# Transformer block: gated FFNs, convolution, gated linear attention, gated projection

A Trainium2 kernel in Tile, and a series of changes to it. Each change is traced through the code, then its result is given.

The kernel keeps the residual rows in eight `hT` tiles and runs two gated FFNs, a mixing stage and a final gated projection over 512 tokens. Most fp32 matmuls on weights are done as three F32R products of high and low halves; most FFN units use a Strassen-like form (`m1` to `m7`) over halves of the token and feature axes. Weights stream through six-slot tags `raw`, `wh` and `wl`, most activations live in the 20 two-half tiles of tag `A`, and sums build up in PSUM banks. The `Ordered` wrappers chain instructions of an engine while `in_order(True)` holds; in most of the last stage the `pe`, `dve` and `act` chains are off and single edges are added by `behind`. Most other ordering comes from the dependencies tracked on tiles and from slot reuse.

## The inputs

The reference program's inputs, by name, type and shape:

~~~text
x: float32 [1, 512, 1024]
p: float32 [1, 1, 512, 256]
ffn1_norm: float32 [1, 1024]
ffn1_w_in: float32 [1, 1024, 5632]
ffn1_w_out: float32 [1, 2816, 1024]
mix_norm: float32 [1, 1024]
w_in: float32 [1, 1024, 2576]
conv_w: float32 [1, 31, 512]
conv_b: float32 [1, 512]
conv_ln_g: float32 [1, 512]
conv_ln_b: float32 [1, 512]
gate_w_up: float32 [1, 16, 256]
gate_b: float32 [1, 256]
gla_norm: float32 [1, 512]
w_out: float32 [1, 1024, 1024]
ffn2_norm: float32 [1, 1024]
ffn2_w_in: float32 [1, 1024, 5632]
ffn2_w_out: float32 [1, 2816, 1024]
ple_norm: float32 [1, 1024]
ple_w_gate: float32 [1, 1024, 1024]
ple_w_proj: float32 [1, 256, 1024]
final_norm: float32 [1024]
~~~

## The kernel

This version passes the check below. Parts that the changes do not touch are left out, as marked.

~~~python
from contextlib import ExitStack
import concourse.bass as bass
import concourse.tile as tile
from concourse import mybir
from concourse.masks import make_identity
from concourse._compat import with_exitstack
F32 = mybir.dt.float32
F32R = mybir.dt.float32r
I32 = mybir.dt.int32
AF = mybir.ActivationFunctionType
ALU = mybir.AluOpType
PSUM = bass.MemoryType.PSUM
P = 128
SEQ = 512
D = 1024
DC = D // P
DFF = 2816
D_CONV = 512
WIDTH = 31
PAD = WIDTH - 1
HK = 64
HV = 128
CH = 64
NCH = SEQ // CH
TB = SEQ // P
RANK = 16
D_PLE = 256
EPS = 1e-6
HALF = SEQ // 2
CUTS = ((0, 4), (4, 8), (8, 12), (12, 16), (16, 22))
class Ordered:
    def __init__(self, tc, engine):
        self.tc, self.engine, self.on, self.last, self.latest = tc, engine, False, None, None
# ... lines 34 to 44 left out
    def behind(self, inst, first):
        self.tc.add_manual_dep(inst.ins, first.ins.name,
                               mybir.DependencyInfo(mybir.DependencyClass.NoSync, mybir.DependencyReason.DATA),
                               reason="order")
@with_exitstack
def block_kernel(ctx: ExitStack, tc: tile.TileContext, a: dict, out: bass.AP):
    nc = tc.nc
    pe, dve, act, pool = (Ordered(tc, e) for e in (nc.tensor, nc.vector, nc.scalar, nc.gpsimd))
    def in_order(on):
        for e in (pe, dve, act):
            e.on, e.last = on, None
    cp = ctx.enter_context(tc.tile_pool(name="const", bufs=1))
    big = ctx.enter_context(tc.tile_pool(name="big", bufs=1))
    wp = ctx.enter_context(tc.tile_pool(name="w", bufs=1))
    tp = ctx.enter_context(tc.tile_pool(name="tmp", bufs=2))
    pp = ctx.enter_context(tc.tile_pool(name="ps", bufs=8, space=PSUM))
    uid = [0]
    def nm(s):
        uid[0] += 1
        return f"{s}_{uid[0]}"
    NA = 20
    NCV = 4
    other = {}
    whole_of = {}
    def bt2(dt=F32R, s="a"):
        t = big.tile([P, 2, SEQ], dt, tag="A", bufs=NA, name=nm(s))
        hi, lo = t[:, 0], t[:, 1]
        whole_of[id(hi)] = hi, t
        return hi, lo
    def bt(dt=F32, s="a"):
        if dt not in other:
            t, other[dt] = bt2(dt, s)
            return t
        return other.pop(dt)
    def cvt(dt=F32, s="cv"):
        return big.tile([P, SEQ], dt, tag="CV", bufs=NCV, name=nm(s))
    def tmp(s, w=SEQ, dt=F32, bufs=2):
        return tp.tile([P, w], dt, tag=s, bufs=bufs, name=nm(s))
    wide, turn_no, narrow_only = [None, None], [0], [True]
    def region(double):
        if wide[0] != double:
            if wide[1] is not None:
                wide[1].close()
            wide[:] = double, ExitStack()
            wide.append(wide[1].enter_context(tc.tile_pool(name=nm("pw"), bufs=1, space=PSUM)))
        return wide[-1]
    def bank2():
        return region(True).tile([P, 2, SEQ], F32, tag="mm2", bufs=1, name=nm("pd"))
    def spare():
        return region(False).tile([P, SEQ], F32, tag="mm", bufs=2, name=nm("ps"))
    def bank():
        turn_no[0] += 1
        if not narrow_only[0] and turn_no[0] % 7 in (5, 6):
            return spare()
        return pp.tile([P, SEQ], F32, tag="mm", bufs=5, name=nm("ps"))
    def aux():
        return pp.tile([P, SEQ], F32, tag="aux", bufs=1, name=nm("ax"))
    zeros = cp.tile([P, P], F32, name="zeros")
    dve.memset(zeros, 0.0)
    ident = cp.tile([P, P], F32, name="ident")
    make_identity(nc, ident)
    ones = cp.tile([P, 1], F32, name="ones")
    pool.memset(ones, 1.0)
    negh = cp.tile([P, 16], F32, name="negh")
    pool.memset(negh, -0.5)
    vecs = [("ffn1_norm", 8), ("mix_norm", 8), ("ffn2_norm", 8), ("ple_norm", 8),
            ("conv_b", 4), ("conv_ln_g", 4), ("conv_ln_b", 4), ("gate_b", 2), ("gla_norm", 4)]
    nrow = sum(n for _, n in vecs) - 8
    vcols = {}
    def columns(names, n, tile_name, queue):
        row = cp.tile([n, P], F32, name=tile_name + "r")
        col = cp.tile([P, n], F32, name=tile_name)
# ... lines 117 to 122 left out
        def turn():
            ps = aux()
            pe.transpose(ps[:, 0:n], row, ident[:n, :n])
            dve.tensor_copy(col, ps[:, 0:n])
        return turn
    def vec(name, c):
        return vcols[name, c]
    warm = cp.tile([P, 1], F32, name="warm")
    act.copy(warm, ones)
    in_order(True)
    def warm_up(n, zeroed=0):
        idle = bank()
        for _ in range(zeroed):
            pe.matmul(idle[:, 0:P], zeros, zeros, start=True, stop=True)
        for _ in range(n):
            pe.transpose(idle[:, 0:P], ident, ident)
# ... lines 139 to 148 left out
    def halves(src, s):
        hi, lo = bt2(s=s)
        act.copy(hi, src)
        return hi, lo, lambda: dve.tensor_tensor(out=lo, in0=src, in1=hi.bitcast(F32), op=ALU.subtract)
# ... lines 153 to 158 left out
    def raw(nk, ncol):
        return wp.tile([P, 1024], F32, tag="raw", bufs=6, name=nm("wr"))[:, :nk * ncol].rearrange(
            "p (k c) -> p k c", k=nk)
    def fetch(r3, src, k0, nk, c0, ncol):
        nc.sync.dma_start(out=r3, in_=src[k0 * P:(k0 + nk) * P, c0:c0 + ncol].rearrange("(k p) c -> p k c", p=P))
    def load(src, k0, nk, c0, ncol):
        r3 = raw(nk, ncol)
        fetch(r3, src, k0, nk, c0, ncol)
        return r3
    def high(r3):
        nk, nc_ = r3.shape[1], r3.shape[2]
        hi = wp.tile([P, 1024], F32R, tag="wh", bufs=6, name=nm("wh"))
        lo = wp.tile([P, 1024], F32R, tag="wl", bufs=6, name=nm("wl"))
# ... lines 172 to 174 left out
        return h3, l3, r3
    def low(w, engine=dve):
        h3, l3, r3 = w
        engine.tensor_tensor(out=l3, in0=r3, in1=h3.bitcast(F32), op=ALU.subtract)
        return h3, l3
    def added(w):
        h3, l3, r3 = w
        act.mul(l3, r3, -1.0)
        pool.dma_start(out=l3.bitcast(F32), in_=r3, accum_op=ALU.add)
        return w
    def parts(r3):
        return low(high(r3))
    def mm3(ps, wh, wl, xh, xl, first, last):
        pe.matmul(ps, wh, xh, start=first, stop=False)
        pe.matmul(ps, wh, xl, start=False, stop=False)
        pe.matmul(ps, wl, xh, start=False, stop=last)
    def ahead(src, c0, ncol):
        return [[added(w) for w in high4(load(src, 0, DC, c, P))] for c in range(c0, c0 + ncol, P)]
# ... lines 193 to 199 left out
    def rows_of(w, k):
        part, kk = (w[k // 4], k % 4) if isinstance(w, list) else (w, k)
        return part[0][:, kk, :], part[1][:, kk, :]
    def zblock(w, x, mid={}):
        ps = bank()
        for k in range(DC):
# ... lines 206 to 209 left out
        return ps
    def rsqrt_mean(ss, n, w, bufs=3, between=None):
        ms = tmp("ms", 16)[:, :w]
        dve.tensor_scalar(ms, ss, 1.0 / n, EPS, ALU.mult, ALU.add)
# ... lines 214 to 247 left out
    class Norm:
        def __init__(self, engine=dve):
            self.engine = engine
            self.acc = bt(s="sqacc")
            self.n = 0
# ... lines 253 to 260 left out
        def rows(self):
            return rsqrt_mean(colsum([self.acc]), D, TB)
    def mul(ps, w, x, first, last, ks=range(4)):
        (wh, wl), k0 = w, ks[0]
        for k in ks:
            xh, xl = x[k]
            for i in range(2):
                cs = slice(i * P, (i + 1) * P)
                o = ps[:, i * HALF:(i + 1) * HALF]
                end = last and k == ks[-1] and i == 1
                pe.matmul(o, wh[:, k - k0, cs], xh, start=(first and k == ks[0] and i == 0), stop=False, skip_group_check=True)
                pe.matmul(o, wh[:, k - k0, cs], xl, start=False, stop=False, skip_group_check=True)
                pe.matmul(o, wl[:, k - k0, cs], xh, start=False, stop=end, skip_group_check=True)
    def two(t):
        return t.rearrange("p (k c) -> p k c", k=2)
    def mul2(ps, w, x, first, last):
        wh, wl = w
        for k in range(4):
            both_, xh = x[k]
            for i in range(2):
                cs = slice(i * P, (i + 1) * P)
                pe.matmul(two(ps[:, i]), wh[:, k, cs], both_, start=(first and k == 0), stop=False, skip_group_check=True)
                pe.matmul(ps[:, i, 0:HALF], wl[:, k, cs], xh, start=False, stop=last and k == 3, skip_group_check=True)
    def sub(out, x, y):
        dve.tensor_tensor(out=out, in0=x, in1=y, op=ALU.subtract)
    T_KEYS = {"t2": (1, 1), "t3": (0, 1), "t1": (0, 0), "t4": (1, 0)}
    class Right:
        def __init__(self, rows, gname):
            self.rows, self.gname = rows, gname
            self.raw, self.op = {}, {}
            for k in range(2):
                for half in range(2):
                    hs = slice(half * HALF, (half + 1) * HALF)
                    self.op[f"b{k + 1}{half + 1}"] = [tuple(t[:, hs] for t in rows[4 * k + c]) for c in range(4)]
        def pieces(self, k, jp):
            for half in range(2):
                t = self.raw[k, half, jp] = two(bt(s="xg"))
                for jj in range(2):
                    c = 4 * k + 2 * jp + jj
                    act.activation(t[:, jj], hT[c][:, half * HALF:(half + 1) * HALF], AF.Copy, scale=vec(self.gname, c))
        def sums1(self, jp):
            b11, b12 = self.raw[0, 0, jp], self.raw[0, 1, jp]
            sub(b11, b12, b11)
# ... lines 304 to 331 left out
            def go(*todo):
                return lambda *_: [f() for f in todo]
# ... lines 334 to 338 left out
    class Left:
        def __init__(self, w, f):
            self.w, self.f, self.done, self.cut = w, f, {}, {}
        def fetch(self, *names):
            for name in names:
                if not hasattr(self, name):
                    c0 = self.f * P + (DFF if name[1] == "2" else 0)
                    setattr(self, name, load(self.w, 4 * (name[2] == "2"), 4, c0, 2 * P))
        def sum(self, out, x, y, op=ALU.subtract):
            dve.tensor_tensor(out=out, in0=x, in1=y, op=op)
        def tile(self):
            return wp.tile([P, 1024], F32, tag="sm", bufs=2, name=nm("sm")).rearrange("p (k c) -> p k c", k=4)
        def part(self, name, engine=None):
            if name not in self.done:
                self.done[name] = low(self.cut.pop(name, None) or high(getattr(self, name)), engine or dve)
            return self.done[name]
        def cast(self, *names):
            for name in names:
                self.cut[name] = high(getattr(self, name))
        def add_part(self, *names):
            for name in names:
                self.done[name] = added(high(getattr(self, name)))[:2]
        def s12(self):
            if hasattr(self, "s1"):
                return
            self.s1, self.s2 = self.tile(), self.tile()
# ... lines 365 to 377 left out
    hT = [big.tile([P, SEQ], F32, tag="H", bufs=DC, name=nm("h")) for _ in range(DC)]
    hg, xps, xt, squares = [], [], {}, []
    def load_x(c, n, times=1):
        nt = TB // n
        for h in range(n):
# ... lines 383 to 389 left out
            for i in range(n):
                xt.setdefault(c + i, []).extend(tile_[:, t, i * P:(i + 1) * P] for t in range(nt))
    def turn_x(c, between=None):
        ps = bank()
        for t in range(TB):
            if between and t == 2:
                between()
            pe.transpose(ps[:, t * P:(t + 1) * P], xt[c][t], ident)
        xps.append(ps)
    def split_x(c):
        hg.append(gsplit(xps[c], vec("ffn1_norm", c), "hg"))
    def keep_x(c):
        (act.copy if c % 2 else dve.tensor_copy)(hT[c], xps[c])
# ... lines 403 to 411 left out
    wraw, wpart = [raw(2, 4 * P) for _ in range(4)], []
    def load_w(k, n, queue=None):
        for i, c0 in enumerate((0, DFF)):
            (queue or nc.sync).dma_start(
                out=wraw[k // 2][:, k % 2:k % 2 + n, i * 2 * P:(i + 1) * 2 * P],
                in_=ffn1_in[k * P:(k + n) * P, c0:c0 + 2 * P].rearrange("(k p) c -> p k c", p=P))
    def split_w(k, n, copy=act.copy, cols=1):
        if k % 2 == 0:
            wpart.append([wp.tile([P, 1024], F32R, tag=t, bufs=6, name=nm(t)).rearrange("p (k c) -> p k c", k=2)
                          for t in ("wh", "wl")])
        hi, lo = (t[:, k % 2:k % 2 + n] for t in wpart[-1])
        src = wraw[k // 2][:, k % 2:k % 2 + n]
        for i in range(cols):
            cs = slice(i * 4 * P // cols, (i + 1) * 4 * P // cols)
            copy(hi[:, :, cs], src[:, :, cs])
        dve.tensor_tensor(out=lo, in0=src, in1=hi.bitcast(F32), op=ALU.subtract)
    def take(k, between):
        wh, wl = (t[:, k % 2] for t in wpart[k // 2])
        xh, xl = hg[k]
        for i, (w, x) in enumerate(((wh, xh), (wl, xh), (wh, xl))):
            for b in (0, 2, 1, 3):
                c0 = (b // 2 + 2 * (b % 2)) * P
                pe.matmul(ps0[b], w[:, c0:c0 + P], x, start=(k == i == 0), stop=(k == DC - 1 and i == 2))
            if i == 1:
                between()
# ... lines 437 to 446 left out
    w1 = Left(ffn1_in, 2)
    w1.fetch("a11", "a12")
    made = [columns(vecs[1:], nrow, "vcol", nc.sync), bt(s="cwrow")[0:WIDTH, :],
            bt(s="gwurow")[:, 0:2 * P]]
    nc.sync.dma_start(out=made[1], in_=a["conv_w"][0])
    for i in range(P // RANK):
        nc.sync.dma_start(out=made[2][i * RANK:(i + 1) * RANK, :], in_=a["gate_w_up"][0])
    turn_x(0, turn_vec)
    warm_up(4)
    ps0 = [bank(), bank(), spare(), spare()]
    split_w(0, 1, dve.tensor_copy, 2)
    split_x(0)
    mid = []
    def rows_x():
        ss = tmp("cs", 16)[:, :TB]
        dve.tensor_reduce(out=ss, in_=ssx[:, 0:4 * len(sums)].rearrange("p (i t) -> p t i", t=TB),
                          axis=mybir.AxisListType.X, op=ALU.add)
        mid.append(rsqrt_mean(ss, D, TB, between=lambda: w1.part("a11")))
    for c in range(DC):
        nxt = {0: (1,), 1: (2, 3), 3: (4, 5), 5: (6, 7)}.get(c, ())
        take(c, lambda: [turn_x(n) for n in nxt])
        if c < 3:
            split_w(c + 1, 1)
        elif c in (3, 5):
            split_w(c + 1, 2)
        for n in nxt:
# ... lines 473 to 476 left out
        if c == 6:
            rows_x()
            w1.part("a12")
    xb = Right(hg, "ffn1_norm")
    steps = xb.steps()
    steps[0]()
    steps[1]()
    def constants():
        _, cwrow, gwurow = made
        gwu = cp.tile([P, 2 * P], F32, name="gwu")
        act.copy(gwu, gwurow)
        cw = cp.tile([P, 4 * WIDTH], F32, name="cw")
# ... lines 489 to 492 left out
        mean = cp.tile([P, P], F32, name="mean")
        pool.memset(mean, 1.0 / D_CONV)
        m1, m2 = (bt(s="m1")[:, 0:4 * CH].rearrange("p (c t) -> p c t", t=CH) for _ in range(2))
        mask = cp.tile([P, 4, CH], I32, name="mask")
# ... lines 497 to 504 left out
        nbias = cp.tile([P, 2], F32, name="nbias")
# ... lines 506 to 508 left out
    AHEAD = 4
# ... lines 510 to 526 left out
    def ffn(w_in, w_out, x, gname, given, first, rsb, hooks, plain, far={}, casts={}, adds=()):
# ... lines 528 to 535 left out
        def row(i):
            return got['rsb'][:, i * HALF:(i + 1) * HALF].unsqueeze(1).to_broadcast([P, 2, HALF])
        def times_row(src, i, name):
            o = tmp(name)
            dve.tensor_tensor(out=two(o), in0=two(src), in1=row(i), op=ALU.mult)
            return o
        def silu(g):
            s = tmp("s")
            act.activation(s, g, AF.Silu)
            return s
        def plus(ps, t, i, name):
            o = tmp(name)
            if len(ps.shape) == 3:
                dve.tensor_tensor(out=two(o), in0=ps[:, :, 0:HALF], in1=two(t), op=ALU.add)
                dve.tensor_tensor(out=two(o), in0=ps[:, :, HALF:], in1=two(o), op=ALU.add)
            else:
                dve.tensor_tensor(out=o, in0=ps, in1=t, op=ALU.add)
            dve.tensor_tensor(out=two(o), in0=two(o), in1=row(i), op=ALU.mult)
            return o
        def scaled(ps, name):
            o = tmp(name)
            dve.tensor_tensor(out=o, in0=ps, in1=got['rsb'], op=ALU.mult)
            return o
        def gated_block(p, s, u, i):
            if not hasattr(p, "m"):
                p.m = tmp("m", 2 * SEQ, bufs=1).rearrange("p (f c) -> p f c", f=2)
            dve.tensor_tensor(out=p.m[:, i], in0=u, in1=s, op=ALU.mult)
        def snap(ps, name, **kw):
            o = tmp(name, **kw)
            act.copy(o, ps)
            return o
        def gated(p, s, u, i):
            if not hasattr(p, "m"):
                p.m = tmp("m", 2 * SEQ, bufs=1).rearrange("p (f c) -> p f c", f=2)
            dve.tensor_tensor(out=p.m[:, :, i * HALF:(i + 1) * HALF], in0=two(u), in1=two(s), op=ALU.mult)
        def act_parts(p):
            c = [c for c, (f0, f1) in enumerate(CUTS) if f0 <= p.f < f1][0]
            to = cvt if c % 2 == 0 and p.f == CUTS[c][0] else bt
            p.acts = [split(p.m[:, f, :], "act", to) for f in range(2)]
        def m1(p):
            p.x = bank()
            mul(p.x, p.part("a11"), x.op["b11"], True, False)
            p.a = snap(p.x, "sq", bufs=3)
        def m2(p):
            p.y = bank()
            mul(p.y, p.part("a12"), x.op["b21"], True, True)
            def gate0():
                p.s0 = silu(plus(p.y, p.a, 0, "g1"))
            if p is pairs[start]:
                after["m7" if plain else "m5", start] = [gate0] if plain else [lambda: pairs[start + 1].cast("s1", "s3"), gate0]
                return []
            return [gate0]
        def m6(p):
            mul(p.x, p.part("s2"), x.op["t2"], False, False)
            p.u2 = snap(p.x, "u2", bufs=1)
        def m7(p):
            p.w = bank2()
            mul2(p.w, p.part("s3"), x.op["t3"], True, False)
        def m5(p):
            mul(p.x, p.part("s1"), x.op["t1"], False, False)
            p.u = plus(p.w, snap(p.x, "sq", bufs=3), 1, "u1")
        def m4(p):
            mul2(p.w, p.part("a22"), x.op["t4"], False, True)
            gated(p, p.s0, plus(p.w, p.u2, 0, "u1"), 0)
        def m3(p):
            mul(p.x, p.part("s4"), x.op["b22"], False, True)
            s = silu(times_row(p.x, 1, "g1"))
            if p is pairs[end]:
                return [lambda: gated(p, s, p.u, 1), lambda: act_parts(p)]
            after["m6", p.f // 2 + 1] = [lambda: act_parts(p)]
            return [lambda: gated(p, s, p.u, 1)]
        def plain_unit(j):
            up, i, k = j // 4, j // 2 % 2, j % 2
            def run(p):
                if not j:
                    p.g, p.s = {}, {}
                if not k:
                    p.x = bank()
                ps = p.x
                wh, wl = p.part(f"a{1 + up}{1 + k}")
# ... lines 616 to 621 left out
                    def gate():
                        p.s[i] = silu(scaled(ps, "g1"))
# ... lines 624 to 631 left out
        USES = {"m1": ("a11", m1), "m2": ("a12", m2), "m6": ("s2", m6), "m7": ("s3", m7), "m5": ("s1", m5),
                "m4": ("a22", m4), "m3": ("s4", m3)}
        def unit(kind, i):
# ... lines 635 to 645 left out
            else:
                part, run = USES[kind]
                before = []
            if kind in ("m1", "m2"):
                before.append((7, lambda: p.fetch(part)))
            elif kind == "m6":
                before += [(9, lambda: p.fetch("a21", "a22")), (6, p.s12)]
            elif kind in ("m7", "m3"):
                before.append((6, p.s3_ if kind == "m7" else p.s4_))
            if (kind, i) in casts:
                before.append((casts[kind, i], lambda: p.cast(part)))
            if part:
                make = p.add_part if (kind, i) in adds else p.part
                before.append((far.get((kind, i), AHEAD + (kind == "m5")), lambda: make(part)))
            return before, lambda: go(run)
        def second(cut):
# ... lines 662 to 666 left out
            def piece(n, g, begin, final, key=None):
                def get():
                    got[f0, n, g] = load(w_out, f0 + g * nk, nk, n * P, 2 * P)
                def make():
                    got[f0, n, g] = parts(got[f0, n, g])
                def run():
                    left = []
                    wh, wl = got.pop((f0, n, g))
                    for i in range(2):
                        if begin:
                            ps[n + i] = (spare if last and n == 4 else bank)()
                        cs = slice(i * P, (i + 1) * P)
                        for kk in range(nk):
                            k = g * nk + kk
                            f = f0 + k
                            mm3(ps[n + i], wh[:, kk, cs], wl[:, kk, cs], *pairs[f // 2].acts[f % 2],
                                k == 0, k == kn - 1)
                        if final:
                            h = hT[n + i]
                            dve.scalar_tensor_tensor(out=h, in0=ps[n + i], scalar=0.5, in1=h,
                                                     op0=ALU.mult, op1=ALU.add)
                            if last:
                                hi, lo = bt2(s="hg")
                                act.activation(hi, h, AF.Copy, scale=vec(gname, n + i))
                                left.append((h, hi, lo, vec(gname, n + i)))
                    if key:
                        hooks.get(key, lambda *_: None)()
                    if not left:
                        return []
                    def lower():
                        for h, hi, lo, g in left:
                            dve.scalar_tensor_tensor(out=lo, in0=h, scalar=g, in1=hi.bitcast(F32),
                                                     op0=ALU.mult, op1=ALU.subtract)
                            nhg.append((hi, lo))
                    lower()
                    for h, *_ in left:
                        norm.add(h)
                return [(7, get), (AHEAD, make)], run
            if not last:
                return [piece(n, 0, True, True, ("g2", f0) if n == 0 else None) for n in range(0, DC, 2)]
            return ([piece(n, 0, True, False, ("last", n)) for n in range(0, 6, 2)],
                    [piece(n, 1, False, True, ("rest", n)) for n in range(0, 6, 2)]
                    + [piece(6, 0, True, False, ("rest", 6)), piece(6, 1, False, True, ("rest", 7))])
        units, had = [], set()
        def add(kind, i):
            if 0 <= i < npair and (kind, i) not in had:
                had.add((kind, i))
                units.append(unit(kind, i))
# ... lines 715 to 760 left out
    w_ahead = []
    def sums_hooks(x, names, at):
        h = {}
        for name, key in zip(names, at):
            h[key] = lambda *_, name=name: x.split(name)
        return h
# ... lines 767 to 774 left out
    FAR = {("h5", 1): 3, ("m1", 2): 3}
    CASTS = {("h5", 1): 4, ("m1", 2): 4}
    ADDS = {("h4", 1), ("m2", 2)}
# ... lines 778 to 781 left out
    C_Q, C_K = 2 * D_CONV, 2 * D_CONV + 256
    C_V, C_R, C_G = C_K + 256, C_K + 768, C_K + 1280
    in_order(True)
    def pair(c0):
        return [load(w_in, 0, DC, c0 + i * P, P) for i in range(2)]
# ... lines 787 to 813 left out
    def glu_value(ps):
        a1 = tmp("u1")
        dve.tensor_tensor(out=a1, in0=ps, in1=rsb, op=ALU.mult)
        return a1
    def glu_out(a1, sg):
        g = bt(s="glu")
        dve.tensor_tensor(out=g, in0=a1, in1=sg, op=ALU.mult)
        glu.append(g)
        conv.append(conv_steps(len(glu) - 1))
# ... lines 823 to 911 left out
    def end_decay(j):
# ... lines 913 to 917 left out
        dc = cp.tile([P, NCH], F32, name=nm("decay"))
        dve.tensor_copy(dc, epos[j].rearrange("p (c t) -> p c t", t=CH)[:, :, CH - 1])
        decay.append(dc)
    def q_out(j, ps):
        for lst, e in ((qneg, eneg), (qdec, epos)):
            t = bt(s="q")
            dve.tensor_tensor(out=t, in0=ps, in1=e[j], op=ALU.mult)
            lst.append(t)
    def k_out(j, ps):
        for lst, e in ((kdec, edec), (kneg, eneg), (kpos, epos)):
            t = bt(s="k")
            dve.tensor_tensor(out=t, in0=ps, in1=e[j], op=ALU.mult)
            lst.append(t)
# ... lines 931 to 953 left out
    taps(2)
    def tokblock(w, t, mid={}):
        ps = bank()
        ts = slice(t * P, (t + 1) * P)
# ... lines 958 to 1016 left out
    def out_of(t, h):
        c = 2 * (t % 2) + h // 2
        return ops[2 * (t // 2) + h % 2][:, c * HV:(c + 1) * HV]
    def outputs(t2):
        ops.extend([bank(), bank()])
        for t in (2 * t2, 2 * t2 + 1):
# ... lines 1023 to 1038 left out
    def chain(cs):
        for c in cs:
            for j in range(2):
                state(j, c)
# ... lines 1043 to 1075 left out
    def oload(n):
        for i in range(n, n + 2):
            raw_o[i] = load(a["w_out"][0], 0, DC, i * P, P)
    def ohigh(n):
        return (high4 if n in (4, 5) else high)(raw_o[n])
    mix = [None] * 8
    half = [None] * 8
    def part(ps, w, ks, first, last, mid={}):
        for k in ks:
            if k in mid:
# ... lines 1086 to 1089 left out
            pe.matmul(ps, wh, xl, start=False, stop=(last and k == ks[-1]))
    def first_part(n, w, mid={}):
        ps = bank()
        part(ps, w, range(4, 8), True, False, mid)
        half[n] = (w, ps)
# ... lines 1095 to 1179 left out
    def ln_sums():
        lln.append(rsqrt_mean(colsum([sqs[0]]), D_CONV, TB))
    def ln_out():
        rln = spread(lln[0], copy=False)
        for c in range(5):
            if c < 4:
                t, (hi, lo) = bt(s="yc"), bt2(s="yc")
                dve.tensor_tensor(out=t, in0=acc[c], in1=rln, op=ALU.mult)
                for y in (hi, t):
# ... lines 1189 to 1191 left out
            if c:
                hi, lo = mix[c - 1]
                dve.tensor_tensor(out=lo, in0=yc[c - 1], in1=hi.bitcast(F32), op=ALU.subtract)
        low(wo[7])
    first_part(3, wo[3], {6: ln_sums})
    first_part(6, wo[6], {6: ln_out})
    norm = Norm()
    nhg, later, squares = [], [], []
    def wout_h(n, ps):
        h = hT[n]
        dve.tensor_tensor(out=h, in0=ps, in1=h, op=ALU.add)
        g, (hi, lo) = vec("ffn2_norm", n), bt2(s="hg")
        act.activation(hi, h, AF.Copy, scale=g)
        sq = norm.acc if n == 0 else bt(s="sq")
        act.activation(sq, h, AF.Square)
        squares.append(sq)
        flush()
        def lower():
            dve.scalar_tensor_tensor(out=lo, in0=h, scalar=g, in1=hi.bitcast(F32), op0=ALU.mult, op1=ALU.subtract)
            nhg.append((hi, lo))
        later.append(lower)
    def flush():
        for f in later:
            f()
        later.clear()
    w0.part("a11")
    w0.part("a12")
    for k in range(4):
        for n in range(3):
            w, ps = half[n]
            wh, wl = rows_of(w, k)
            pe.matmul(ps, wh, mix[k][0], start=False, stop=False)
            pe.matmul(ps, wl, mix[k][0], start=False, stop=False)
        for n in range(3):
            pe.matmul(half[n][1], rows_of(half[n][0], k)[0], mix[k][1], start=False, stop=(k == 3))
    pT = []
    def turn_p(k):
        ps = aux()
        for t in range(TB):
            pe.transpose(ps[:, t * P:(t + 1) * P], ptok[t][:, k * P:(k + 1) * P], ident)
        hi, lo = bt2(s="pT")
        act.copy(hi, ps)
        dve.tensor_tensor(out=lo, in0=ps, in1=hi.bitcast(F32), op=ALU.subtract)
        pT.append((hi, lo))
    for n in range(7):
        if n > 2:
            part(half[n][1], half[n][0], range(0, 4), False, True)
        wout_h(n, half[n][1])
        if n in (3, 4):
            w0.add_part(("a21", "a22")[n - 3])
    first_part(7, wo[7])
    part(half[7][1], half[7][0], range(0, 4), False, True)
    wout_h(7, half[7][1])
    flush()
    for sq in squares[1:]:
        dve.tensor_tensor(out=norm.acc, in0=norm.acc, in1=sq, op=ALU.add)
    hg = nhg
    narrow_only[0] = True
    def plain_block(p, up, i, mid={}):
        ps = (spare if i else bank)()
        cs = slice(i * P, (i + 1) * P)
        for k in range(DC):
            if k in mid:
                mid[k]()
            wh, wl = p.part(f"a{1 + up}{1 + k // 4}")
            mm3(ps, wh[:, k % 4, cs], wl[:, k % 4, cs], *hg[k], k == 0, k == DC - 1)
        return ps
    mid = []
    xb = Right(hg, "ffn2_norm")
    steps = xb.steps()
    steps[0]()
    w1.fetch("a21", "a22")
    w2 = wf[2]
    w2.fetch("a11", "a12")
    g0 = plain_block(w0, 0, 0)
    steps[1]()
    steps[2]()
    u0 = plain_block(w0, 1, 0, {4: lambda: mid.append(norm.rows())})
    steps[3]()
    w1.add_part("a11", "a12")
    steps[4]()
    w1.s12()
    g1_ = plain_block(w0, 0, 1, {1: lambda: mid.append(spread(mid[0]))})
    xb.split("t2", "t3")
    w2.add_part("a11")
    w1.add_part("a22")
    w1.part("s2")
    w1.s3_()
    u1_ = plain_block(w0, 1, 1)
    xb.split("t1")
    w1.part("s3")
# ... lines 1283 to 1287 left out
    def narrow(tag, bufs, s_):
        return wp.tile([P, 1024], F32, tag=tag, bufs=bufs, name=nm(s_)).rearrange("p (k c) -> p k c", k=2)
    def quarter(to, k, e, tag="raw", bufs=6):
        for jp in range(2):
            to.append(narrow(tag, bufs, "wq"))
            fetch(to[-1], w_gate, 4 * k + 2 * jp, 2, e * SEQ, SEQ)
    praw, s1, n2, gfin = [], [], [], []
    def project_in():
        for e in range(2):
            praw.append([bt(s="pw") for _ in range(2)])
            for k in range(2):
                nc.sync.dma_start(out=praw[e][k], in_=a["ple_w_proj"][0][k * P:(k + 1) * P, e * SEQ:(e + 1) * SEQ])
    def project(e):
        hi, lo = (wp.tile([P, 1024], F32R, tag=t, bufs=6, name=nm(t)).rearrange("p (k c) -> p k c", k=2)
                  for t in ("wh", "wl"))
        for k in range(2):
            act.copy(hi[:, k], praw[e][k])
            dve.tensor_tensor(out=lo[:, k], in0=praw[e][k], in1=hi[:, k].bitcast(F32), op=ALU.subtract)
        wproj.append((hi, lo))
    HS = [slice(h * HALF, (h + 1) * HALF) for h in range(2)]
    def row_sums(jp):
        s1.append(two(bt(s="s1")))
        n2.append(two(bt(s="n2")))
        for jj in range(2):
            c = 2 * jp + jj
            x1, n = s1[jp][:, jj], n2[jp][:, jj]
            act.activation(x1, hT[4 + c][:, HS[1]], AF.Copy, scale=vec("ple_norm", 4 + c))
            for h, op, out_ in ((1, ALU.add, x1), (0, ALU.subtract, n)):
                dve.scalar_tensor_tensor(out=out_, in0=hT[c][:, HS[h]], scalar=vec("ple_norm", c), in1=x1,
                                         op0=ALU.mult, op1=op)
    def q_high(to, src, jp):
        to.append(added(high(src[jp])))
    def first_sum(jp):
        sub(q11[jp], q12[jp], q11[jp])
    def second_sum(jp):
        t2.append(narrow("sm", 2, "sm"))
        sub(t2[jp], q11[jp], q22[jp])
    def third_sum(jp):
        act.mul(q12[jp], q12[jp], -1.0)
        pool.dma_start(out=q12[jp], in_=q22[jp], accum_op=ALU.add)
    def final_in():
        for i in range(2):
            gfin.append(bt(s="gfin"))
            nc.sync.dma_start(out=gfin[i], in_=a["final_norm"][i * SEQ:(i + 1) * SEQ].partition_broadcast(P))
    def todo(*fs):
        return lambda *_: [f(*v) for f, *v in fs]
    hooks.update({("last", 2): todo((act.activation, warm, ones, AF.Sigmoid), (quarter, q11, 0, 0), (quarter, q21, 1, 0, "sm", 2), (quarter, q12, 0, 1)),
                  ("last", 4): todo((q_high, b11, q11, 0), (quarter, q22, 1, 1), (project_in,)),
                  ("rest", 0): todo((q_high, b11, q11, 1)),
                  ("rest", 2): todo((q_high, b21, q21, 0), (first_sum, 0), (third_sum, 0)),
                  ("rest", 4): todo((q_high, b21, q21, 1), (first_sum, 1), (third_sum, 1)),
                  ("rest", 6): todo((final_in,), (row_sums, 0))})
    hg, norm = ffn(ffn2_in, a["ffn2_w_out"][0], xb, "ple_norm", wf, ((g0, u0), (g1_, u1_)), mid[1], hooks, (), {("m5", 1): 4, ("m6", 2): 3, ("m1", 3): 3, ("m2", 3): 3}, {("m6", 2): 4, ("m1", 3): 4})
    def of_rows(k, h):
        return [tuple(t[:, HS[h]] for t in hg[4 * k + c]) for c in range(4)]
    a11, a12, a21, a22 = of_rows(0, 0), of_rows(1, 0), of_rows(0, 1), of_rows(1, 1)
    s3 = [None, None]
    def row_diff(jp):
        s3[jp] = two(bt(s="s3"))
        for jj in range(2):
            h = hT[2 * jp + jj]
            dve.tensor_tensor(out=s3[jp][:, jj], in0=h[:, HS[0]], in1=h[:, HS[1]], op=ALU.subtract)
    def row_last(jp):
        for jj in range(2):
            c = 4 + 2 * jp + jj
            dve.scalar_tensor_tensor(out=n2[jp][:, jj], in0=hT[c][:, HS[0]], scalar=vec("ple_norm", c),
                                     in1=n2[jp][:, jj], op0=ALU.mult, op1=ALU.add)
    def split_rows(src, jp):
        hi, lo = (two(t) for t in bt2(s="s"))
        act.copy(hi, src[jp])
        sub(lo, src[jp], hi.bitcast(F32))
        return [(hi[:, jj], lo[:, jj]) for jj in range(2)]
    def split_diff(jp):
        hi, lo = (two(t) for t in bt2(s="s"))
        for jj in range(2):
            g = vec("ple_norm", 2 * jp + jj)
            act.activation(hi[:, jj], s3[jp][:, jj], AF.Copy, scale=g)
            dve.scalar_tensor_tensor(out=lo[:, jj], in0=s3[jp][:, jj], scalar=g, in1=hi[:, jj].bitcast(F32),
                                     op0=ALU.mult, op1=ALU.subtract)
        return [(hi[:, jj], lo[:, jj]) for jj in range(2)]
    def times(ps, x, w, first=False, last=False, blocks=((0, 1),), cols=slice(0, SEQ)):
        for group in blocks:
            for k in range(4):
                xh, xl = x[k]
                wh, wl = (t[:, k % 2, cols] for t in w[k // 2][:2])
                for i in group:
                    ts = slice(i * P, (i + 1) * P)
                    o = ps[i][:, cols]
                    begin, end = first and k == 0, last and k == 3
                    pe.matmul(o, xh[:, ts], wh, start=begin, stop=False, skip_group_check=True)
                    pe.matmul(o, xl[:, ts], wh, start=False, stop=False, skip_group_check=True)
                    pe.matmul(o, xh[:, ts], wl, start=False, stop=end, skip_group_check=True)
    ssf = tmp("ssf", 16, bufs=1)
    sse = tmp("sse", 16, bufs=1)
    hf, hl = {}, {}
    def inputs(t, e, spare=False):
        wh, wl = wproj[e][:2]
        ts = slice(t * P, (t + 1) * P)
        pq, pt = bank(), aux() if spare else bank()
        for k in range(2):
            xh, xl = pT[k]
            pe.matmul(pq, xh[:, ts], wh[:, k, :], start=(k == 0), stop=False)
            pe.matmul(pq, xl[:, ts], wh[:, k, :], start=False, stop=False)
            pe.matmul(pq, xh[:, ts], wl[:, k, :], start=False, stop=(k == 1))
        for c in range(4):
            pe.transpose(pt[:, c * P:(c + 1) * P], hT[4 * e + c][:, ts], ident)
        return pq, pt
# ... lines 1395 to 1423 left out
    def body(*args):
        for _ in parts_of(*args):
            pass
# ... lines 1427 to 1432 left out
    def newton(t):
        ms, r, q = roots[t]
        dve.scalar_tensor_tensor(out=q, in0=r, scalar=ms, in1=r, op0=ALU.mult, op1=ALU.mult)
        dve.tensor_scalar(q, q, -0.5, 1.5, ALU.mult, ALU.add)
    def times_root(t):
        _, r, q = roots[t]
        dve.tensor_tensor(out=q, in0=q, in1=r, op=ALU.mult)
    def scaled_out(t, e, src):
        y = bt(s="y")
        act.activation(y, src, AF.Copy, scale=roots[t][2])
        put(t, e, y)
    def put(t, e, y):
        nc.sync.dma_start(out=out[0, t * P:(t + 1) * P, e * SEQ:(e + 1) * SEQ], in_=y)
    def first_half(t, e):
        y = bt(s="y")
        act.activation(y, hf[t], AF.Copy, scale=roots[t][2])
        put(t, e, y)
    def second_half(t, e):
        y = bt(s="y")
        dve.scalar_tensor_tensor(out=y, in0=hl[t], scalar=roots[t][2], in1=gfin[e], op0=ALU.mult, op1=ALU.mult)
        put(t, e, y)
# ... lines 1454 to 1460 left out
    def kept(ps, name, **kw):
        o = tmp(name, **kw)
        act.copy(o, ps)
        return o
    def plus(ps, o):
        dve.tensor_tensor(out=o, in0=ps, in1=o, op=ALU.add)
        return o
    in_order(False)
    squared, summed = act.latest, dve.latest
    def later_high(t):
        w = high(t)
        act.behind(act.latest, squared)
        return w
    x_, y_ = [bank(), bank()], [bank(), bank()]
    times(x_, a11, b11, first=True)
    second_sum(0)
    second_sum(1)
    dve.behind(dve.latest, summed)
    row_sums(1)
    t1, t3 = q11, q12
    n2_ = [x for jp in range(2) for x in split_rows(n2, jp)]
    project(0)
    m1 = [kept(p_, "sq", bufs=3) for p_ in x_]
    times(y_, a12, b21, first=True, last=True)
    b2 = [low(later_high(t)) if t is t2[1] else parts(t) for t in t2]
    pool.on, pool.last = True, None
    b3 = [added(later_high(t)) for t in t3]
    rs = norm.rows()
    i0 = inputs(0, 0)
    z0 = plus(y_[0], m1[0])
    i1 = inputs(1, 0, True)
    z1 = plus(y_[1], m1[1])
    times(x_, n2_, b2)
    row_diff(0)
    row_diff(1)
    s3_ = [x for jp in range(2) for x in split_diff(jp)]
    for jp in range(2):
        pool.dma_start(out=t2[jp], in_=w_gate[(4 + 2 * jp) * P:(6 + 2 * jp) * P, 0:SEQ]
                       .rearrange("(k p) c -> p k c", p=P), accum_op=ALU.add)
    pool.on = False
    body(0, 0, z0, *i0)
    body(1, 0, z1, *i1)
    b1 = [parts(t1[0])]
    both = tmp("m", 2 * SEQ, bufs=1).rearrange("p (f c) -> p f c", f=2)
    for i in range(2):
        act.copy(both[:, i], x_[i])
    w_ = [bank(), bank()]
    times(w_, s3_, b3, first=True)
    s1_ = split_rows(s1, 0)
    row_last(0)
    b1.append(parts(t1[1]))
    s1_ += split_rows(s1, 1)
    row_last(1)
    project(1)
    times(x_, s1_, b1)
    b4 = [parts(t) for t in t2]
    x5 = [kept(p_, "sq", bufs=3) for p_ in x_]
    i2 = inputs(2, 1)
    z2 = plus(w_[0], x5[0])
    i3 = inputs(3, 1, True)
    z3 = plus(w_[1], x5[1])
    times(w_, a22, b4, last=True)
    body(2, 1, z2, *i2)
    body(3, 1, z3, *i3)
    b22 = [added(high(t)) for t in q22]
# ... lines 1526 to 1533 left out
    whole(3, 0, z3, *i3)
    cols = [slice(0, HALF), slice(HALF, SEQ)]
    times(x_, s4_, b22, last=True, blocks=((1,),), cols=cols[0])
    i1 = inputs(1, 1, True)
    for engine in (act, dve):
        engine.on, engine.last = True, None
    t0, t1a = parts_of(0, 1, x_[0], *i0), parts_of(1, 1, x_[1], *i1, 0, HALF, dve)
    for part_ in (t0, t1a, t0, t0, t1a, t0):
        next(part_)
# ... lines 1543 to 1549 left out
    times_root(0)
    body(1, 1, x_[1], *i1, HALF, SEQ, dve)
    root(1)
    ms, r, q = roots[1]
    first_half(0, 0)
    scaled_out(0, 1, gained)
    nh = tmp("nh", 16, bufs=1)[:, 0:1]
    dve.tensor_scalar(nh, ms, -0.5, None, ALU.mult)
    dve.scalar_tensor_tensor(out=q, in0=r, scalar=nh, in1=r, op0=ALU.mult, op1=ALU.mult)
    dve.scalar_tensor_tensor(out=q, in0=q, scalar=1.5, in1=r, op0=ALU.add, op1=ALU.mult)
    scaled_out(1, 0, hf[1])
    second_half(1, 1)
    wide[1].close()
_INS = ["x", "p", "ffn1_norm", "ffn1_w_in", "ffn1_w_out", "mix_norm", "w_in", "conv_w", "conv_b",
        "conv_ln_g", "conv_ln_b", "gate_w_up", "gate_b", "gla_norm", "w_out", "ffn2_norm",
        "ffn2_w_in", "ffn2_w_out", "ple_norm", "ple_w_gate", "ple_w_proj", "final_norm"]
def kernel(**inputs):
    import numpy as np
    import concourse.bacc as bacc
    from concourse.bass_utils import run_bass_kernel_spmd
    nc = bacc.Bacc("TRN2", target_bir_lowering=False, num_devices=1, dynamic_dma_scratch_size=4096)
    arrays, aps = {}, {}
    for name in _INS:
        v = np.ascontiguousarray(inputs[name])
        arrays[f"in_{name}"] = v
        aps[name] = nc.dram_tensor(f"in_{name}", v.shape, mybir.dt.from_np(v.dtype), kind="ExternalInput").ap()
    out = nc.dram_tensor("out", (1, SEQ, D), F32, kind="ExternalOutput").ap()
# ... lines 1577 to 1581 left out
~~~

## The check

Each version is built for the chip and then run in the instruction-level simulator with its race detector on. The run must end, and the outputs must be finite and agree with the reference within bounds. A version can fail by a data race (a PSUM bank conflict among them), a semaphore race, a deadlock, NaN or inf, wrong values, a read of memory that it has not written, or a refusal by the build. The simulator fills memory that was never written with NaN and refuses most reads of bytes that still belong to an earlier tile. Tile gives a tile its slot at its first write; tiles of one tag take their slots in the order in which the code first writes them, while other ready work may be reordered; a deadlock over slots is found when the kernel is built.

## Change 1, to the kernel above

~~~diff
--- before.py
+++ after.py
@@ -275,12 +275,11 @@
         return t.rearrange("p (k c) -> p k c", k=2)
     def mul2(ps, w, x, first, last):
         wh, wl = w
-        for k in range(4):
-            both_, xh = x[k]
-            for i in range(2):
-                cs = slice(i * P, (i + 1) * P)
-                pe.matmul(two(ps[:, i]), wh[:, k, cs], both_, start=(first and k == 0), stop=False, skip_group_check=True)
-                pe.matmul(ps[:, i, 0:HALF], wl[:, k, cs], xh, start=False, stop=last and k == 3, skip_group_check=True)
+        at = [(k, i, slice(i * P, (i + 1) * P)) for k in range(4) for i in range(2)]
+        for k, i, cs in at:
+            pe.matmul(two(ps[:, i]), wh[:, k, cs], x[k][0], start=(first and k == 0), stop=False, skip_group_check=True)
+        for k, i, cs in at:
+            pe.matmul(ps[:, i, 0:HALF], wl[:, k, cs], x[k][1], start=False, stop=last and k == 3, skip_group_check=True)
     def sub(out, x, y):
         dve.tensor_tensor(out=out, in0=x, in1=y, op=ALU.subtract)
     T_KEYS = {"t2": (1, 1), "t3": (0, 1), "t1": (0, 0), "t4": (1, 0)}
@@ -1500,6 +1499,7 @@
     pool.on = False
     body(0, 0, z0, *i0)
     body(1, 0, z1, *i1)
+    squared = act.latest
     b1 = [parts(t1[0])]
     both = tmp("m", 2 * SEQ, bufs=1).rearrange("p (f c) -> p f c", f=2)
     for i in range(2):
@@ -1513,7 +1513,7 @@
     row_last(1)
     project(1)
     times(x_, s1_, b1)
-    b4 = [parts(t) for t in t2]
+    b4 = [low(later_high(t)) for t in t2]
     x5 = [kept(p_, "sq", bufs=3) for p_ in x_]
     i2 = inputs(2, 1)
     z2 = plus(w_[0], x5[0])
~~~

The change makes `mul2` issue all its matmuls on `x[k][0]` before those on `x[k][1]`, and builds `b4` through `later_high` with `squared` reassigned after `body(1, 0, z1, *i1)`. Two things are to be checked: whether each bank of `ps` keeps its accumulation group intact in the new order, and whether the edge from `squared` to the `b4` casts leaves the waits and the `wh`/`wl` slots without a cycle.

In `m7`, `ps` is `p.w = bank2()`, a `[P, 2, SEQ]` tile, so each `ps[:, i]` is 512 fp32 columns, one 2 KiB bank. The first loop puts four matmuls over all 512 columns of each bank, and only `k == 0` carries `start`. By the Trainium skill's PSUM page a start clears written-bits in its own bank only, so the start in bank 1 leaves bank 0 intact. The second loop adds four matmuls per bank to columns `0:HALF`, whose bits are already set. No start follows, and `m4` passes `first=False`. The 16 matmuls per call are unchanged.

`later_high` reads `act.latest` after `high(t)`, and the two `act.copy(both[:, i], x_[i])` lie after the new `squared`, so the edge runs from later ACT code to earlier. `body(1, 0, z1, *i1)` uses nothing made from `b4`.

For slots, `wproj[0]`, two `b3`, two `b1` and `wproj[1]` fill the six `wh` and six `wl`. `b4` needs two of each; `times(w_, s3_, b3, first=True)` and `times(x_, s1_, b1)` release four. Both precede `b4`, so every wait leads backwards.

Verdict: it passes the check.

Result: the version passed the check.

## Change 2, on top of change 1

~~~diff
--- before.py
+++ after.py
@@ -1499,7 +1499,6 @@
     pool.on = False
     body(0, 0, z0, *i0)
     body(1, 0, z1, *i1)
-    squared = act.latest
     b1 = [parts(t1[0])]
     both = tmp("m", 2 * SEQ, bufs=1).rearrange("p (f c) -> p f c", f=2)
     for i in range(2):
~~~

The change removes the second assignment of `squared`, so the `b4` casts in `later_high` are ordered behind the instruction recorded right after `in_order(False)`. Two things are to be checked: whether `act.latest` inside `later_high` names the cast that the edge is meant to hold, and whether the `b4` casts, free to run before the `body` calls, get their `wh` and `wl` slots without a circular wait.

`later_high` calls `high(t)` and reads `act.latest` at once, before `low` issues its subtraction on `dve`. `squared` was recorded right after `in_order(False)`; the `kept` copies for `m1` and the two copies into `both` follow it on ACT. The instruction named is therefore later in the code than `squared`, and the edge cannot point forward. It carries no data: the casts read `t2[jp]`, written by the accumulating `pool.dma_start`, and the tracked dependency on that tile holds them whatever `squared` is.

In tag order the `b4` tiles come after `b1`, `b1`, `wproj[1]`. By then `wproj[0]`, two `b3`, two `b1` and `wproj[1]` can hold all six `wh` and six `wl` slots. The two `b4` pairs wait for slots among the four of each that `times(w_, s3_, b3, first=True)` and `times(x_, s1_, b1)` free, and both calls stand earlier.

`in_order(False)` sets `e.on` to False for `pe`, `dve` and `act`, so no chain puts a `body` call behind a waiting cast. What `body(0, 0, z0, *i0)` and `body(1, 0, z1, *i1)` receive comes from `y_`, `m1`, `wproj[0]`, `pT` and `hT`, none of it made from `b4`. No circle forms.

Verdict: it passes the check.

Result: the version passed the check.

## Change 3, to the kernel above

This one passes the check and is taken as given; later changes start from it.

~~~diff
--- before.py
+++ after.py
@@ -80,22 +80,19 @@
         return big.tile([P, SEQ], dt, tag="CV", bufs=NCV, name=nm(s))
     def tmp(s, w=SEQ, dt=F32, bufs=2):
         return tp.tile([P, w], dt, tag=s, bufs=bufs, name=nm(s))
-    wide, turn_no, narrow_only = [None, None], [0], [True]
-    def region(double):
-        if wide[0] != double:
-            if wide[1] is not None:
-                wide[1].close()
-            wide[:] = double, ExitStack()
-            wide.append(wide[1].enter_context(tc.tile_pool(name=nm("pw"), bufs=1, space=PSUM)))
-        return wide[-1]
+    halves_left, turn_no, narrow_only = [], [0], [True]
     def bank2():
-        return region(True).tile([P, 2, SEQ], F32, tag="mm2", bufs=1, name=nm("pd"))
-    def spare():
-        return region(False).tile([P, SEQ], F32, tag="mm", bufs=2, name=nm("ps"))
+        return pp.tile([P, 2, SEQ], F32, tag="mm2", bufs=1, name=nm("pd"))
     def bank():
+        if narrow_only[0]:
+            return pp.tile([P, SEQ], F32, tag="mm", bufs=5, name=nm("ps"))
         turn_no[0] += 1
-        if not narrow_only[0] and turn_no[0] % 7 in (5, 6):
-            return spare()
+        if turn_no[0] % 7 == 5:
+            t = bank2()
+            halves_left.append(t[:, 1])
+            return t[:, 0]
+        if halves_left:
+            return halves_left.pop()
         return pp.tile([P, SEQ], F32, tag="mm", bufs=5, name=nm("ps"))
     def aux():
         return pp.tile([P, SEQ], F32, tag="aux", bufs=1, name=nm("ax"))
@@ -453,7 +450,8 @@
         nc.sync.dma_start(out=made[2][i * RANK:(i + 1) * RANK, :], in_=a["gate_w_up"][0])
     turn_x(0, turn_vec)
     warm_up(4)
-    ps0 = [bank(), bank(), spare(), spare()]
+    ps0 = bank2()
+    ps0 = [bank(), bank(), ps0[:, 0], ps0[:, 1]]
     split_w(0, 1, dve.tensor_copy, 2)
     split_x(0)
     mid = []
@@ -582,7 +580,7 @@
             def gate0():
                 p.s0 = silu(plus(p.y, p.a, 0, "g1"))
             if p is pairs[start]:
-                after["m7" if plain else "m5", start] = [gate0] if plain else [lambda: pairs[start + 1].cast("s1", "s3"), gate0]
+                after["m5", start] = [gate0] if plain else [lambda: pairs[start + 1].cast("s1", "s3"), gate0]
                 return []
             return [gate0]
         def m6(p):
@@ -673,8 +671,12 @@
                     left = []
                     wh, wl = got.pop((f0, n, g))
                     for i in range(2):
-                        if begin:
-                            ps[n + i] = (spare if last and n == 4 else bank)()
+                        if begin and last and n == 4:
+                            if not i:
+                                double = bank2()
+                            ps[n + i] = double[:, i]
+                        elif begin:
+                            ps[n + i] = bank()
                         cs = slice(i * P, (i + 1) * P)
                         for kk in range(nk):
                             k = g * nk + kk
@@ -1247,8 +1249,12 @@
         dve.tensor_tensor(out=norm.acc, in0=norm.acc, in1=sq, op=ALU.add)
     hg = nhg
     narrow_only[0] = True
+    late_banks = []
     def plain_block(p, up, i, mid={}):
-        ps = (spare if i else bank)()
+        if i and not late_banks:
+            t = bank2()
+            late_banks.extend((t[:, 1], t[:, 0]))
+        ps = late_banks.pop() if i else bank()
         cs = slice(i * P, (i + 1) * P)
         for k in range(DC):
             if k in mid:
@@ -1337,7 +1343,7 @@
                   ("rest", 2): todo((q_high, b21, q21, 0), (first_sum, 0), (third_sum, 0)),
                   ("rest", 4): todo((q_high, b21, q21, 1), (first_sum, 1), (third_sum, 1)),
                   ("rest", 6): todo((final_in,), (row_sums, 0))})
-    hg, norm = ffn(ffn2_in, a["ffn2_w_out"][0], xb, "ple_norm", wf, ((g0, u0), (g1_, u1_)), mid[1], hooks, (), {("m5", 1): 4, ("m6", 2): 3, ("m1", 3): 3, ("m2", 3): 3}, {("m6", 2): 4, ("m1", 3): 4})
+    hg, norm = ffn(ffn2_in, a["ffn2_w_out"][0], xb, "ple_norm", wf, ((g0, u0), (g1_, u1_)), mid[1], hooks, (), {("m5", 1): 4, ("m6", 2): 3, ("m1", 3): 3, ("m2", 3): 3}, {("m6", 2): 4})
     def of_rows(k, h):
         return [tuple(t[:, HS[h]] for t in hg[4 * k + c]) for c in range(4)]
     a11, a12, a21, a22 = of_rows(0, 0), of_rows(1, 0), of_rows(0, 1), of_rows(1, 1)
@@ -1559,7 +1565,6 @@
     dve.scalar_tensor_tensor(out=q, in0=q, scalar=1.5, in1=r, op0=ALU.add, op1=ALU.mult)
     scaled_out(1, 0, hf[1])
     second_half(1, 1)
-    wide[1].close()
 _INS = ["x", "p", "ffn1_norm", "ffn1_w_in", "ffn1_w_out", "mix_norm", "w_in", "conv_w", "conv_b",
         "conv_ln_g", "conv_ln_b", "gate_w_up", "gate_b", "gla_norm", "w_out", "ffn2_norm",
         "ffn2_w_in", "ffn2_w_out", "ple_norm", "ple_w_gate", "ple_w_proj", "final_norm"]
~~~

## Change 4, on top of change 3

~~~diff
--- before.py
+++ after.py
@@ -87,7 +87,7 @@
         if narrow_only[0]:
             return pp.tile([P, SEQ], F32, tag="mm", bufs=5, name=nm("ps"))
         turn_no[0] += 1
-        if turn_no[0] % 7 == 5:
+        if turn_no[0] % 7 == 3:
             t = bank2()
             halves_left.append(t[:, 1])
             return t[:, 0]
@@ -1209,6 +1209,7 @@
         squares.append(sq)
         flush()
         def lower():
+            lo = bt(F32R, "hgL")
             dve.scalar_tensor_tensor(out=lo, in0=h, scalar=g, in1=hi.bitcast(F32), op0=ALU.mult, op1=ALU.subtract)
             nhg.append((hi, lo))
         later.append(lower)
@@ -1231,7 +1232,7 @@
         ps = aux()
         for t in range(TB):
             pe.transpose(ps[:, t * P:(t + 1) * P], ptok[t][:, k * P:(k + 1) * P], ident)
-        hi, lo = bt2(s="pT")
+        hi, lo = bt(F32R, "pTH"), bt(F32R, "pTL")
         act.copy(hi, ps)
         dve.tensor_tensor(out=lo, in0=ps, in1=hi.bitcast(F32), op=ALU.subtract)
         pT.append((hi, lo))
@@ -1248,13 +1249,8 @@
     for sq in squares[1:]:
         dve.tensor_tensor(out=norm.acc, in0=norm.acc, in1=sq, op=ALU.add)
     hg = nhg
-    narrow_only[0] = True
-    late_banks = []
     def plain_block(p, up, i, mid={}):
-        if i and not late_banks:
-            t = bank2()
-            late_banks.extend((t[:, 1], t[:, 0]))
-        ps = late_banks.pop() if i else bank()
+        ps = bank()
         cs = slice(i * P, (i + 1) * P)
         for k in range(DC):
             if k in mid:
@@ -1359,7 +1355,7 @@
             dve.scalar_tensor_tensor(out=n2[jp][:, jj], in0=hT[c][:, HS[0]], scalar=vec("ple_norm", c),
                                      in1=n2[jp][:, jj], op0=ALU.mult, op1=ALU.add)
     def split_rows(src, jp):
-        hi, lo = (two(t) for t in bt2(s="s"))
+        hi, lo = two(bt(F32R, "sH")), two(bt(F32R, "sL"))
         act.copy(hi, src[jp])
         sub(lo, src[jp], hi.bitcast(F32))
         return [(hi[:, jj], lo[:, jj]) for jj in range(2)]
~~~

The change moves the `mm2` turn to 3, takes several `F32R` halves from `bt`, and lets `plain_block` use `bank()` without resetting `narrow_only`. Two things are to be checked: whether tag `A` has slots enough when `lower` takes its own `lo` beside the `bt2` pair, and whether every half from `halves_left` is used up before another `bank2()` tile is first written.

`wout_h` still calls `bt2(s="hg")` for each of eight rows, so eight tag `A` tiles stay held by `hi`, their second halves now unwritten. `lo = bt(F32R, "hgL")` adds eight halves, four more tiles. The rows own 12 of `NA = 20` slots until `m1` to `m3` of the last pair have read them. The eight `xg` pieces alternate half 0 and half 1, so the four half-0 pieces, sources of `t1` and `t4`, sit in four tiles. Each of `t1` to `t3` is four (hi, lo) pairs of `HALF` columns, two tiles.

At `xb.split("t2", "t3")`, 12 + 4 + 2 for `t2` makes at least 18; `t3` and `t1` need four more, 22 against 20. A cast without a slot waits for `m6` to read `t2`, for the `t1` and `t4` casts, or for `m3`. Under `in_order(True)` these stand behind it, and `m7` reads `t3` itself. The circle is closed.

`halves_left` is a second hazard: a `p.x` in an `mm2` half would live from `m1` to `m3`, across the `bank2()` of `m7`. `ffn` is called after these splits, so tag `A` stops first.

Verdict: it deadlocks.

Result: the version deadlocked.

~~~text
DeadlockException: Deadlock detected!
Tile wr_845_5350 (needed by I-5351, InstDMACopy from kernel.py::160) is waiting for a slot of tag 'raw' of pool 'w' (bufs=6); all of that tag's slots are held by wr_749_4808, wr_750_4810, wr_799_5127, wr_800_5129, wr_801_5131, wr_802_5133.
Tile t3_824_5275 (needed by I-5276, InstTensorCopy from kernel.py::37) is waiting for a slot of tag 'A' of pool 'big' (bufs=20); all of that tag's slots are held by hgL_780_4993, hgL_784_5017, hgL_792_5063, hgL_797_5112, hg_777_4985, hg_778_4989, hg_781_4996, hg_782_5013, hg_787_5037, hg_790_5059, hg_793_5078, hg_795_5108, ptok_741_4758, sq_796_5110, t2_822_5269, t2_823_5272, xg_798_5124, xg_804_5162, xg_805_5168, xg_812_5216.
If the tiles on a line above must be live at the same time, raise bufs= for their tag or give some of them another tag.
[cut]
~~~

## Change 5, on top of change 3

~~~diff
--- before.py
+++ after.py
@@ -87,7 +87,7 @@
         if narrow_only[0]:
             return pp.tile([P, SEQ], F32, tag="mm", bufs=5, name=nm("ps"))
         turn_no[0] += 1
-        if turn_no[0] % 7 == 5:
+        if turn_no[0] % 7 == 4:
             t = bank2()
             halves_left.append(t[:, 1])
             return t[:, 0]
@@ -1209,6 +1209,7 @@
         squares.append(sq)
         flush()
         def lower():
+            lo = bt(F32R, "hgL")
             dve.scalar_tensor_tensor(out=lo, in0=h, scalar=g, in1=hi.bitcast(F32), op0=ALU.mult, op1=ALU.subtract)
             nhg.append((hi, lo))
         later.append(lower)
@@ -1231,7 +1232,7 @@
         ps = aux()
         for t in range(TB):
             pe.transpose(ps[:, t * P:(t + 1) * P], ptok[t][:, k * P:(k + 1) * P], ident)
-        hi, lo = bt2(s="pT")
+        hi, lo = bt(F32R, "pTH"), bt(F32R, "pTL")
         act.copy(hi, ps)
         dve.tensor_tensor(out=lo, in0=ps, in1=hi.bitcast(F32), op=ALU.subtract)
         pT.append((hi, lo))
@@ -1248,13 +1249,8 @@
     for sq in squares[1:]:
         dve.tensor_tensor(out=norm.acc, in0=norm.acc, in1=sq, op=ALU.add)
     hg = nhg
-    narrow_only[0] = True
-    late_banks = []
     def plain_block(p, up, i, mid={}):
-        if i and not late_banks:
-            t = bank2()
-            late_banks.extend((t[:, 1], t[:, 0]))
-        ps = late_banks.pop() if i else bank()
+        ps = bank()
         cs = slice(i * P, (i + 1) * P)
         for k in range(DC):
             if k in mid:
@@ -1359,7 +1355,7 @@
             dve.scalar_tensor_tensor(out=n2[jp][:, jj], in0=hT[c][:, HS[0]], scalar=vec("ple_norm", c),
                                      in1=n2[jp][:, jj], op0=ALU.mult, op1=ALU.add)
     def split_rows(src, jp):
-        hi, lo = (two(t) for t in bt2(s="s"))
+        hi, lo = two(bt(F32R, "sH")), two(bt(F32R, "sL"))
         act.copy(hi, src[jp])
         sub(lo, src[jp], hi.bitcast(F32))
         return [(hi[:, jj], lo[:, jj]) for jj in range(2)]
~~~

The change moves the `mm2` turn to 4, allocates `lo` inside `lower`, takes `pT` and `split_rows` halves from `bt`, and drops the `narrow_only` reset with `late_banks`. Two things are to be checked: whether `mm2` tiles from `bank()` and from `m7` never need the single slot at once, and whether every reader of the `hg` rows reads the `lo` that `lower` writes, within the tag `A` slots.

`m7` takes `p.w = bank2()` and `m4` finishes it, in a tag `mm2` of one slot. With `narrow_only[0] = True` gone, nothing printed there keeps `m1` from drawing `p.x` out of an `mm2` half, and a `p.x` so drawn, live until `m3`, would block that `bank2()`. `m7` runs inside `ffn`, though, and `ffn` is called after `xb.split("t2", "t3")` and `xb.split("t1")`.

Inside `lower`, `lo` is a local name, written and then appended as `(hi, lo)` to `nhg`; `hg = nhg`, so `plain_block` reads the written rows. The space is what fails first. The unwritten second half of each `bt2(s="hg")` tile stays with its `hi`: eight tiles, plus four for the eight `hgL` halves, 12 of 20 slots held until `m1` to `m3` of the last pair have read them. Four tiles hold the half-0 `xg` pieces behind `t1` and `t4`, and `t2` takes two: at least 18.

`t3` and `t1` want two each, 22 in all. The cast that finds tag `A` full waits on `m6`, `m3` and the later `t1` and `t4` casts. All are ordered behind it, and `m7` needs `t3`, so no slot is ever freed.

Verdict: it deadlocks.

Result: the version deadlocked.

~~~text
DeadlockException: Deadlock detected!
Tile wr_846_5351 (needed by I-5352, InstDMACopy from kernel.py::160) is waiting for a slot of tag 'raw' of pool 'w' (bufs=6); all of that tag's slots are held by wr_749_4808, wr_750_4810, wr_799_5127, wr_800_5129, wr_801_5131, wr_802_5133.
Tile t3_824_5275 (needed by I-5276, InstTensorCopy from kernel.py::37) is waiting for a slot of tag 'A' of pool 'big' (bufs=20); all of that tag's slots are held by hgL_780_4993, hgL_784_5017, hgL_792_5063, hgL_797_5112, hg_777_4985, hg_778_4989, hg_781_4996, hg_782_5013, hg_787_5037, hg_790_5059, hg_793_5078, hg_795_5108, ptok_741_4758, sq_796_5110, t2_822_5269, t2_823_5272, xg_798_5124, xg_804_5162, xg_805_5168, xg_812_5216.
If the tiles on a line above must be live at the same time, raise bufs= for their tag or give some of them another tag.
[cut]
~~~
